# A change to a kernel

A Trainium2 kernel in Tile. Each change is traced through the code before it is run; then its result is given, and at the end why.

## The reference

~~~python
import jax, jax.numpy as jnp
from jax import lax
import numpy as np
D_MODEL = 1024
BATCH = 1
SEQ = 512
DEPTH = 2
GRID_W = 64
CTX_LEN = 256
N_MIXERS = 2
N_POOL_GROUPS = 4
POOL_WINDOWS = (2, 4, 8, 16)
POOL_GROUP_DIM = D_MODEL // N_POOL_GROUPS
HEAD_DIM = 128
N_Q_HEADS = D_MODEL // HEAD_DIM
N_KV_HEADS = 2
Q_PER_KV = N_Q_HEADS // N_KV_HEADS
QKV_DIM = (N_Q_HEADS + 2 * N_KV_HEADS) * HEAD_DIM
ROPE_THETA = 10000.0
Q_BLOCK = 128
D_FF = 4 * D_MODEL
N_MOD = 6
EPS = 1e-6
N_POOL_LAYERS = (DEPTH + 1) // 2
N_ATTN_LAYERS = DEPTH // 2
kernel_name = 'hybrid_pool_attn_dit_block'
def rms_norm(x, g):
    xf = x.astype(jnp.float32)
    y = xf * lax.rsqrt(jnp.mean(xf * xf, axis=-1, keepdims=True) + EPS)
    return (y * g.astype(jnp.float32)).astype(x.dtype)
def ada_mods(cond, w, b):
    m = (jax.nn.silu(cond) @ w + b)[..., None, :]
    return jnp.split(m, N_MOD, axis=-1)
def modulate(h, shift, scale):
    return h * (1.0 + scale) + shift
def pool_mixer(h, w_pool, pool_scale):
    B, L, D = h.shape
    t = jnp.arange(L)
    hf = h.astype(jnp.float32)
    cs = jnp.concatenate([jnp.zeros((B, 1, D), jnp.float32), jnp.cumsum(hf, axis=1)], axis=1)
    outs = []
    for g, w in enumerate(POOL_WINDOWS):
        sl = slice(g * POOL_GROUP_DIM, (g + 1) * POOL_GROUP_DIM)
        lo = jnp.clip(t - w // 2, 0, L)
        hi = jnp.clip(t + w - w // 2, 0, L)
        csg = cs[..., sl]
        cnt = (hi - lo).astype(jnp.float32)[:, None]
        mean = (jnp.take(csg, hi, axis=1) - jnp.take(csg, lo, axis=1)) / cnt
        diff = (mean - hf[..., sl]).astype(h.dtype)
        outs.append(diff @ w_pool[g])
    return jnp.concatenate(outs, axis=-1) * pool_scale
def axial_rope_tables(L):
    rows = L // GRID_W
    row = jnp.broadcast_to(jnp.arange(rows)[:, None], (rows, GRID_W)).reshape(L).astype(jnp.float32)
    col = jnp.broadcast_to(jnp.arange(GRID_W)[None, :], (rows, GRID_W)).reshape(L).astype(jnp.float32)
    half = HEAD_DIM // 2
    inv_freq = jnp.power(jnp.float32(ROPE_THETA), -jnp.arange(0, half, 2, dtype=jnp.float32) / half)
    ang_r = row[:, None] * inv_freq
    ang_c = col[:, None] * inv_freq
    return (jnp.cos(ang_r)[:, None, :], jnp.sin(ang_r)[:, None, :],
            jnp.cos(ang_c)[:, None, :], jnp.sin(ang_c)[:, None, :])
def _rotate(x, cos, sin):
    x1, x2 = jnp.split(x, 2, axis=-1)
    return jnp.concatenate([x1 * cos - x2 * sin, x2 * cos + x1 * sin], axis=-1)
def apply_axial_rope(x, tables):
    cr, sr, cc, sc = tables
    xf = x.astype(jnp.float32)
    half = HEAD_DIM // 2
    out = jnp.concatenate([_rotate(xf[..., :half], cr, sr), _rotate(xf[..., half:], cc, sc)], axis=-1)
    return out.astype(x.dtype)
def qkv_project(h, w_qkv, g_q, g_k):
    B, L, _ = h.shape
    qkv = h @ w_qkv
    q = qkv[..., :N_Q_HEADS * HEAD_DIM].reshape(B, L, N_Q_HEADS, HEAD_DIM)
    k = qkv[..., N_Q_HEADS * HEAD_DIM:(N_Q_HEADS + N_KV_HEADS) * HEAD_DIM].reshape(B, L, N_KV_HEADS, HEAD_DIM)
    v = qkv[..., (N_Q_HEADS + N_KV_HEADS) * HEAD_DIM:].reshape(B, L, N_KV_HEADS, HEAD_DIM)
    return rms_norm(q, g_q), rms_norm(k, g_k), v
def attend(q, k, v):
    s = jnp.einsum('bqhgd,bkhd->bhgqk', q, k).astype(jnp.float32) * (HEAD_DIM ** -0.5)
    p = jax.nn.softmax(s, axis=-1).astype(v.dtype)
    return jnp.einsum('bhgqk,bkhd->bqhgd', p, v)
def attention_mixer(h_lat, h_ctx, w_qkv, g_q, g_k, w_o, need_ctx_out):
    B, L, D = h_lat.shape
    C = h_ctx.shape[1]
    tables = axial_rope_tables(L)
    q_l, k_l, v_l = qkv_project(h_lat, w_qkv, g_q, g_k)
    q_l = apply_axial_rope(q_l, tables)
    k_l = apply_axial_rope(k_l, tables)
    q_c, k_c, v_c = qkv_project(h_ctx, w_qkv, g_q, g_k)
    k_all = jnp.concatenate([k_c, k_l], axis=1)
    v_all = jnp.concatenate([v_c, v_l], axis=1)
    nb = L // Q_BLOCK
    qb = q_l.reshape(B, nb, Q_BLOCK, N_KV_HEADS, Q_PER_KV, HEAD_DIM).transpose(1, 0, 2, 3, 4, 5)
    o_blocks = lax.map(lambda qblk: attend(qblk, k_all, v_all), qb)
    o_lat = o_blocks.transpose(1, 0, 2, 3, 4, 5).reshape(B, L, D) @ w_o
    o_ctx = None
    if need_ctx_out:
        qc = q_c.reshape(B, C, N_KV_HEADS, Q_PER_KV, HEAD_DIM)
        o_ctx = attend(qc, k_c, v_c).reshape(B, C, D) @ w_o
    return o_lat, o_ctx
def sq_relu_mlp(h, w_in, w_out):
    return jnp.square(jax.nn.relu(h @ w_in)) @ w_out
def setup_inputs(seed: int = 0) -> dict:
    key = jax.random.key(seed)
    ks = jax.random.split(key, 20)
    f32 = jnp.float32
    nrm = lambda k, shape: jax.random.normal(k, shape, f32)
    gain = lambda k, shape: 1.0 + 0.05 * nrm(k, shape)
    return {
        'x': nrm(ks[0], (BATCH, SEQ, D_MODEL)),
        'c': nrm(ks[1], (BATCH, D_MODEL)),
        'ctx': nrm(ks[2], (BATCH, CTX_LEN, D_MODEL)),
        'c_ctx': nrm(ks[3], (D_MODEL,)),
        'w_ada': nrm(ks[4], (DEPTH, D_MODEL, N_MOD * D_MODEL)) * (0.5 * D_MODEL ** -0.5),
        'b_ada': 0.01 * nrm(ks[5], (DEPTH, N_MOD * D_MODEL)),
        'g_mix_pre': gain(ks[6], (DEPTH, D_MODEL)),
        'g_mix_post': gain(ks[7], (DEPTH, D_MODEL)),
        'g_mlp_pre': gain(ks[8], (DEPTH, D_MODEL)),
        'g_mlp_post': gain(ks[9], (DEPTH, D_MODEL)),
        'w_pool': nrm(ks[10], (N_POOL_LAYERS, N_POOL_GROUPS, POOL_GROUP_DIM, POOL_GROUP_DIM)) * POOL_GROUP_DIM ** -0.5,
        'pool_scale': 1.0 + 0.1 * nrm(ks[11], (N_POOL_LAYERS, D_MODEL)),
        'w_qkv': nrm(ks[12], (N_ATTN_LAYERS, D_MODEL, QKV_DIM)) * D_MODEL ** -0.5,
        'g_q': gain(ks[13], (N_ATTN_LAYERS, HEAD_DIM)),
        'g_k': gain(ks[14], (N_ATTN_LAYERS, HEAD_DIM)),
        'w_o': nrm(ks[15], (N_ATTN_LAYERS, D_MODEL, D_MODEL)) * D_MODEL ** -0.5,
        'w_mlp_in': nrm(ks[16], (DEPTH, D_MODEL, D_FF)) * D_MODEL ** -0.5,
        'w_mlp_out': nrm(ks[17], (DEPTH, D_FF, D_MODEL)) * D_FF ** -0.5,
    }
def reference(x, c, ctx, c_ctx, w_ada, b_ada, g_mix_pre, g_mix_post, g_mlp_pre, g_mlp_post,
              w_pool, pool_scale, w_qkv, g_q, g_k, w_o, w_mlp_in, w_mlp_out):
    for i in range(DEPTH):
        last = i == DEPTH - 1
        j = i // N_MIXERS
        sh1, sc1, gt1, sh2, sc2, gt2 = ada_mods(c, w_ada[i], b_ada[i])
        csh1, csc1, cgt1, csh2, csc2, cgt2 = ada_mods(c_ctx, w_ada[i], b_ada[i])
        h_lat = modulate(rms_norm(x, g_mix_pre[i]), sh1, sc1)
        h_ctx = modulate(rms_norm(ctx, g_mix_pre[i]), csh1, csc1)
        if i % N_MIXERS == 0:
            y_lat = pool_mixer(h_lat, w_pool[j], pool_scale[j])
            y_ctx = None if last else pool_mixer(h_ctx, w_pool[j], pool_scale[j])
        else:
            y_lat, y_ctx = attention_mixer(h_lat, h_ctx, w_qkv[j], g_q[j], g_k[j], w_o[j], not last)
        x = x + gt1 * rms_norm(y_lat, g_mix_post[i])
        m_lat = sq_relu_mlp(modulate(rms_norm(x, g_mlp_pre[i]), sh2, sc2), w_mlp_in[i], w_mlp_out[i])
        x = x + gt2 * rms_norm(m_lat, g_mlp_post[i])
        if not last:
            ctx = ctx + cgt1 * rms_norm(y_ctx, g_mix_post[i])
            m_ctx = sq_relu_mlp(modulate(rms_norm(ctx, g_mlp_pre[i]), csh2, csc2), w_mlp_in[i], w_mlp_out[i])
            ctx = ctx + cgt2 * rms_norm(m_ctx, g_mlp_post[i])
    return x
_drawn_inputs = setup_inputs
def setup_inputs(seed=0):
    import zlib
    import numpy as np
    out = dict(_drawn_inputs(seed))
    spreads = {}
    factors = {'g_mix_pre': 3.306, 'g_mix_post': 2.891, 'g_mlp_post': 2.846, 'g_q': 8.0, 'g_k': 8.0}
    for name, (base, spread) in spreads.items():
        noise = np.random.default_rng([zlib.crc32(name.encode()), seed]).standard_normal(out[name].shape)
        drawn = base * np.exp(spread * noise) if base else spread * noise
        out[name] = __import__('jax').numpy.asarray(drawn.astype(out[name].dtype))
    for name, factor in factors.items():
        out[name] = (out[name] * factor).astype(out[name].dtype)
    return out
~~~

## The kernel

This version passes the check below. Parts that the changes do not touch are left out, as marked.

~~~python
from contextlib import ExitStack
import numpy as np
import concourse.bass as bass
from concourse import mybir
from concourse._compat import with_exitstack
from concourse.masks import make_identity
F32 = mybir.dt.float32
F32R = mybir.dt.float32r
BF16 = mybir.dt.bfloat16
AF = mybir.ActivationFunctionType
ALU = mybir.AluOpType
AX = mybir.AxisListType
PSUM = bass.MemoryType.PSUM
P = 128
D = 1024
KT = D // P
LAT = 512
CTX = 256
TOK = LAT + CTX
NL = LAT // P
NT = TOK // P
FF = 4096
NG = FF // 256
HD = 128
NQ = 8
NKV = 2
EPS = 1e-6
HALO = 8
BW = P + 2 * HALO
SEGS = ((0, LAT), (LAT, CTX))
SH1, SC1, GT1, SH2, SC2, GT2 = range(6)
NSPLIT = 4
TC_OPTS = dict(schedule_with_timeline_sim=True)
class Steps:
    def __init__(self):
        self.items = []
    def at(self, t, fn, *args):
        self.items.append((t, len(self.items), fn, args))
    def run(self):
        for _, _, fn, args in sorted(self.items, key=lambda z: z[:2]):
            fn(*args)
@with_exitstack
def backbone(ctx: ExitStack, tc, x, c, ctx_in, c_ctx, w_ada, b_ada, g_mix_pre, g_mix_post,
# ... lines 44 to 47 left out
    const = ctx.enter_context(tc.tile_pool(name="const", bufs=1))
    small = ctx.enter_context(tc.tile_pool(name="small", bufs=8))
    rawp = ctx.enter_context(tc.tile_pool(name="rawp", bufs=3))
    tmp = ctx.enter_context(tc.tile_pool(name="tmp", bufs=3))
    psA = ctx.enter_context(tc.tile_pool(name="psA", bufs=2, space=PSUM))
    psB = ctx.enter_context(tc.tile_pool(name="psB", bufs=4, space=PSUM))
    xr = const.tile([P, NT, D], F32, name="xr")
    acc = const.tile([P, NT * D], F32, name="acc")
    gate = const.tile([P, 2, D], F32, name="gate")
    ident = const.tile([P, P], F32, name="ident")
    cols = const.tile([P, 128], F32, name="cols")
    gpc = const.tile([P, 32], F32, name="gpc")
    cond = const.tile([P, KT, 32], F32, name="cond")
    sel = const.tile([P, 32], F32, name="sel")
    mods = [const.tile([P, 48, 2], F32, name=f"mods{i}") for i in range(2)]
    avec = [[const.tile([P, KT, 2], F32, name=f"avec{i}{s}") for s in range(2)] for i in range(2)]
    nhalf = const.tile([P, 4], F32, name="nhalf")
    junk = const.tile([P, D], BF16, name="junk")
    grow = const.tile([P, 2, HD], F32, name="grow")
    ra = const.tile([P, 2 * KT * TOK], F32R, name="ra")
    rb = const.tile([P, 18432], F32R, name="rb")
    unit = [rb[:, 6144 + 4096 * i: 6144 + 4096 * (i + 1)] for i in range(3)]
    hH = ra[:, 0:KT * TOK].rearrange("p (k n) -> p k n", n=TOK)
    hL = ra[:, KT * TOK:].rearrange("p (k n) -> p k n", n=TOK)
    accv = acc.rearrange("p (t n) -> p t n", n=D)
    def raw_load(src, width):
        t = rawp.tile([P, 2048], F32, tag="raw", name="raw")
        sy.dma_start(t.rearrange("p (a b) -> p a b", b=width), src)
        return t
    def work_tile():
        return tmp.tile([P, D], F32, tag="t", name="work")
    def sm_tile(tag):
        return small.tile([P, 8], F32, tag=tag, name=tag, bufs=2 if tag == "gc" else 8)
    def split(raw, hi, lo, pin=False):
        a = sc.copy(hi, raw)
        b = ve.tensor_tensor(out=lo, in0=raw, in1=hi, op=ALU.subtract)
        if pin:
            tc.keep_in_program_order(a)
            tc.keep_in_program_order(b)
    class Ring:
        def __init__(self, slots):
            self.slots, self.n = slots, 0
        def load(self, src, width, pin=False, wait=None):
            raw = raw_load(src, width)
            s = self.slots[self.n % len(self.slots)]
            self.n += 1
            hi, lo = s[:, 0:2048], s[:, 2048:4096]
            if wait is None:
                split(raw, hi, lo, pin)
            else:
                wait.append((raw, hi, lo))
            f = lambda a: a.rearrange("p (k n) -> p k n", n=width)
            return f(hi), f(lo)
    def mean_square(src, ss):
        sc.activation(junk[:, 0:src.shape[-1]], src, AF.Square, scale=float(D) ** -0.5, accum_out=ss)
    def rstd(ss, parts):
        ms, r = sm_tile("ms"), sm_tile("rs")
        gp.tensor_scalar(out=ms[:, 0:1], in0=ss[:, 0:1], scalar1=EPS if parts == 1 else ss[:, 1:2],
                         scalar2=None if parts == 1 else EPS, op0=ALU.add,
                         op1=ALU.bypass if parts == 1 else ALU.add)
        gp.tensor_tensor(out=r[:, 0:1], in0=ms[:, 0:1], in1=nhalf[:, 0:1], op=ALU.pow)
        return r
    def row_rstd(src):
        ss = sm_tile("ss")
        mean_square(src, ss[:, 0:1])
        return rstd(ss, 1)
# ... lines 114 to 137 left out
    pp = psB.tile([P, 512], F32, tag="b", name="pp")
# ... lines 139 to 146 left out
    def ada_mm(i, m, j):
        raw = raw_load(w_ada[i, :, m * D + j * 256: m * D + (j + 1) * 256]
                       .rearrange("(k p) n -> p k n", p=P), 256).rearrange("p (k n) -> p k n", n=256)
        ps = psB.tile([P, 512], F32, tag="b", name="psada")
        for k in range(KT):
            q = 32 * (k % 4)
            te.matmul(ps[q:q + 32, 0:256], cond[:, k, :], raw[:, k, :], start=(k < 4), stop=(k >= 4))
        rows = small.tile([P, 256], F32, tag="rows", name="rows", bufs=3)
        ve.transpose(rows, ps[:, 0:256])
        rowsd[i, m, j] = ps, rows
    def ada_turn(ps, parts, nc_):
        for a in range(4):
            te.matmul(ps[32 * a:32 * a + 32, :].rearrange("p (b c) -> p c b", c=nc_), sel, parts[:, a],
                      start=True, stop=True)
    def ada_sel(i, m, j):
        ps, rows = rowsd.pop((i, m, j))
        ada_turn(ps[:, 256:260], rows.rearrange("p (b a x) -> p a x b", a=4, x=32)[:, :, 0:2, :], 2)
        ada_out(i, m, j, ps[:, 256:260], 2)
    def ada_out(i, m, j, ps, nc_):
        at = m * KT + 2 * j
        ve.tensor_tensor(out=mods[i][:, at:at + 2, 0:nc_], in0=ps.rearrange("p (b c) -> p b c", c=nc_),
                         in1=cols[:, i * 48 + at: i * 48 + at + 2].unsqueeze(2).broadcast_to([P, 2, nc_]),
                         op=ALU.add)
        if m in (SC1, SC2):
            s = 0 if m == SC1 else 1
            g0 = 96 + s * 16 + i * KT + 2 * j
            ve.scalar_tensor_tensor(out=avec[i][s][:, 2 * j:2 * j + 2, 0:nc_], in0=mods[i][:, at:at + 2, 0:nc_],
                                    scalar=1.0,
                                    in1=cols[:, g0:g0 + 2].unsqueeze(2).broadcast_to([P, 2, nc_]),
                                    op0=ALU.add, op1=ALU.mult)
    def ada_sum(i, m, j, nc_):
# ... lines 178 to 180 left out
        for c in range(nc_):
            r = small.tile([P, 256], F32, tag="rows", name="rows", bufs=3)
            z = ve.tensor_scalar(out=r, in0=raw[:, 0, :], scalar1=cond[:, 0, c:c + 1], scalar2=None, op0=ALU.mult)
            rows.append(r)
            tc.keep_in_program_order(z)
        for k in range(1, KT):
# ... lines 187 to 191 left out
        s = small.tile([P, 2, 8], F32, tag="part", name="part", bufs=2)
        ve.tensor_reduce(out=s[:, 0:nc_, :], in_=raw[:, 0:nc_, :].rearrange("p c (g q) -> p c g q", q=32),
                         axis=AX.X, op=ALU.add)
        rowsd[i, m, j] = s, nc_
    def ada_fin(i, m, j):
        part, nc_ = rowsd.pop((i, m, j))
        ps = psB.tile([P, 512], F32, tag="b", name="psada")
        ada_turn(ps[:, 0:2 * nc_], part[:, 0:nc_, :].rearrange("p c (b a) -> p a c b", a=4), nc_)
        ada_out(i, m, j, ps[:, 0:2 * nc_], nc_)
    def ada_at(st, t, i, m, j, gap=1.5):
        st.at(t, ada_mm, i, m, j)
        st.at(t + gap, ada_sel, i, m, j)
    def gate_rows(i, m, ci):
        gc = sm_tile("gc")
        g0 = (0 if m == GT1 else 16) + i * KT
        ve.tensor_tensor(out=gc, in0=mods[i][:, m * KT:(m + 1) * KT, ci], in1=gpc[:, g0:g0 + KT],
                         op=ALU.mult)
        for h in range(2):
            ps = psB.tile([P, 512], F32, tag="b", name="psg")
            for k in range(4):
                te.matmul(ps[:, k * P:(k + 1) * P], gc[:, 4 * h + k:4 * h + k + 1].broadcast_to([P, P]), ident,
                          start=True, stop=True)
            sc.copy(gate[:, ci, 512 * h:512 * h + 512], ps)
    def gated(t, dst, src, n0, n1):
        ve.tensor_tensor(out=dst[:, n0:n1], in0=src, in1=gate[:, 0 if t < NL else 1, n0:n1], op=ALU.mult)
    def residual(t, y, n0=0, n1=D):
        ve.scalar_tensor_tensor(out=xr[:, t, n0:n1], in0=y[:, n0:n1], scalar=rs[t][:, 0:1],
                                in1=xr[:, t, n0:n1], op0=ALU.mult, op1=ALU.add)
    def scaled(dst, t, r):
        ve.tensor_scalar(out=dst, in0=xr[:, t, :], scalar1=r[:, 0:1], scalar2=None, op0=ALU.mult)
    def modulated_pair(t, i, s, hi, lo, works, wide, fine):
        ci = 0 if t < NL else 1
        sh = (SH1, SH2)[s] * KT
        sl = slice(t * P, (t + 2) * P)
        pss = []
        for q in range(4):
            if not wide:
                ps = psB.tile([P, 2, 256], F32, tag="b", name="psx")
            elif q % 2 == 0:
                both = psA.tile([P, 4, 256], F32, tag="a", name="psx")
            if wide:
                ps = both[:, 2 * (q % 2):2 * (q % 2) + 2, :]
            for kk in range(2):
                k = 2 * q + kk
                for u in range(2):
# ... lines 237 to 257 left out
    def xT_psum(k):
        ps = psA.tile([P, 2, 512], F32, tag="a", name="psx")
        for t in range(NT):
            q, o = divmod(t, NL)
            te.transpose(ps[:, q, o * P:(o + 1) * P], accv[:, t, k * P:(k + 1) * P], ident)
        return ps
# ... lines 264 to 272 left out
    def mean_psum(k):
        g = k // 2
        ps = psA.tile([P, 2, 512], F32, tag="a", name="psm")
        for q, n in ((0, NL), (1, NT - NL)):
            te.matmul(ps[:, q, 0:n * P], zero[:, 0:P], zero[:, 0:n * P], start=True, stop=False)
            for i in range(n):
# ... lines 279 to 282 left out
                te.matmul(ps[:, q, lo:hi], accv[:, q * NL + i, k * P:(k + 1) * P],
                          bands[:, v, g, c0:c0 + hi - lo], start=False, stop=(i == n - 1))
        return ps
    wk, rs, mix, yg, first = {}, {}, {}, {}, []
    def rows_a(t):
        rs[t] = row_rstd(xr[:, t, :])
    def rows_b(t):
        scaled(accv[:, t, :], t, rs[t])
    def centred(k):
        pm, px = mean_psum(k), xT_psum(k)
        wm, wh = work_tile(), work_tile()
        for ci, (t0, ln) in enumerate(SEGS):
            sa = avec[0][0][:, k, ci:ci + 1]
            b = mods[0][:, SH1 * KT + k, ci:ci + 1]
            sc.activation(wm[:, t0:t0 + ln], pm[:, ci, 0:ln], AF.Identity, scale=sa, bias=b)
            if ci:
                sc.activation(wh[:, t0:t0 + ln], px[:, ci, 0:ln], AF.Identity, scale=sa, bias=b)
            else:
                ve.tensor_scalar(out=wh[:, t0:t0 + ln], in0=px[:, ci, 0:ln], scalar1=sa, scalar2=b,
                             op0=ALU.mult, op1=ALU.add)
        wm = wm[:, 0:TOK]
        ve.tensor_tensor(out=wm, in0=wm, in1=wh[:, 0:TOK], op=ALU.subtract)
        sc.copy(hH[:, k, :], wm)
        wk[k] = wm
    def centred_lo(k):
        ve.tensor_tensor(out=hL[:, k, :], in0=wk[k], in1=hH[:, k, :], op=ALU.subtract)
    wpH, wpL = rb[:, 0:2048], rb[:, 2048:4096]
    wp3H = wpH.rearrange("p (k n) -> p k n", n=256)
    wp3L = wpL.rearrange("p (k n) -> p k n", n=256)
    def pool_weights():
        wraw = raw_load(w_pool[0].rearrange("g (k p) n -> p (g k) n", p=P), 256)
        pscale = rawp.tile([P, 2048], F32, tag="raw", name="pscale")[:, 0:D]
        sy.dma_start(pscale, pool_scale[0].partition_broadcast(P))
        w4 = wraw.rearrange("p (g k n) -> p g k n", k=2, n=256)
        ve.tensor_tensor(out=w4, in0=w4, in1=pscale.rearrange("p (g n) -> p g n", n=256).unsqueeze(2)
                         .broadcast_to([P, 4, 2, 256]), op=ALU.mult)
        split(wraw, wpH, wpL)
    def pool_a(t):
        sl = slice(t * P, (t + 1) * P)
        pp_ = psA.tile([P, 2, 512], F32, tag="a", name="pspool")
        pss = [pp_[:, 0, :], pp_[:, 1, :]]
        for g in range(4):
            seq = [(a, b, k) for k in (2 * g, 2 * g + 1) for a, b in ((hH, wp3H), (hH, wp3L), (hL, wp3H))]
            for n, (a, b, k) in enumerate(seq):
                te.matmul(pss[g // 2][:, (g % 2) * 256:(g % 2 + 1) * 256], a[:, k, sl], b[:, k, :],
                          start=(n == 0), stop=(n == len(seq) - 1))
        mix[t] = pss
    def pool_ms(t):
        pss = mix[t]
        ss = sm_tile("ss")
        for q in range(2):
            mean_square(pss[q], ss[:, q:q + 1])
        rs[t] = rstd(ss, 2)
    def pool_b(t):
        for q in range(2):
            gated(t, accv[:, t, :], mix[t][q], 512 * q, 512 * q + 512)
    def norm_r(t):
        residual(t, yg.pop(t, accv[:, t, :]))
    def norm_s(t):
        rs[t] = row_rstd(xr[:, t, :])
    def norm_c(t, act=False):
        if act:
            sc.activation(accv[:, t, :], xr[:, t, :], AF.Copy, scale=rs[t][:, 0:1])
        else:
            scaled(accv[:, t, :], t, rs[t])
    def norm_pair(t, i, s, hi, lo, wide=True, fine=False):
        modulated_pair(t, i, s, hi, lo, [accv[:, t, :], accv[:, t + 1, :]], wide, fine)
    def chunks0(g):
        if g == 0:
            return [[(1, 0, 512, 256)], [(0, 0, 0, 256)], [(0, 256, 256, 256)]], [(0, 1, 512, 0), (1, 1, 256, 512)]
        return [[(0, 0, 0, 384), (1, 0, 384, 384)]], [(0, 2, 384, 0)]
    def chunks1(g):
        if g == 0:
            return [[(0, 0, 0, 256)], [(1, 0, 256, 256)]], [(0, 2, 256, 0)]
        return [[(0, 0, 0, 512)]], [(0, 1, 512, 0)]
    CHUNKS = {TOK: chunks0, LAT: chunks1}
    hids1 = [(rb[:, 4096:5120], rb[:, 5120:6144]), (rb[:, 0:1024], rb[:, 1024:2048])]
    hids0 = [(rb[:, 3072 * b:3072 * b + 1536], rb[:, 3072 * b + 1536:3072 * b + 3072]) for b in range(2)]
    class Inner:
        def __init__(self, g, w, aH, aL, hid, chunks_of, ntok):
            self.w, self.a, self.ntok = w, (aH, aL), ntok
            self.hid = [z.rearrange("p (f n) -> p f n", n=ntok) for z in hid]
            self.chunks, self.pieces = chunks_of(g)
            self.ps = {}
        def part(self, c, f):
            (wH, wL), (aH, aL) = self.w, self.a
            if f not in self.ps:
                self.ps[f] = psA.tile([P, 2, 512], F32, tag="a", name="psin")
            ps, fs = self.ps[f], slice(f * P, (f + 1) * P)
            for k in range(KT):
                for n, (w, a) in enumerate(((wH, aH), (wH, aL), (wL, aH))):
                    for bank, o, t0, ln in self.chunks[c]:
                        te.matmul(ps[:, bank, o:o + ln], w[:, k, fs], a[:, k, t0:t0 + ln],
                                  start=(k == 0 and n == 0), stop=(k == KT - 1 and n == 2))
        def square(self, f):
# ... lines 378 to 385 left out
            ve.tensor_tensor(out=lo[:, f, :], in0=q, in1=hi[:, f, :], op=ALU.subtract)
        def run(self, between=None):
            for f in range(2):
                for c in range(len(self.chunks)):
                    self.part(c, f)
                if f and between:
                    between()
                self.square(f)
    ring = Ring(unit)
    def w_in(i, g, rg, pin=False, wait=None):
        return rg.load(w_mlp_in[i, :, g * 256:(g + 1) * 256].rearrange("(k p) n -> p k n", p=P), 256, pin, wait)
    def w_out(i, g, rg, pin=False):
        return rg.load(w_mlp_out[i, g * 256:(g + 1) * 256, :].rearrange("(k p) n -> p k n", p=P), D, pin)
    st = Steps()
    for t in range(NT):
        st.at(4 + 1.5 * t, rows_a, t)
        st.at(5.6 + 1.5 * t, rows_b, t)
    A = lambda u: 17.3 + 2.92 * u
    for u in range(8):
        ada_at(st, A(u), 0, (SC1, SH1)[u % 2], u // 2)
    for k in range(KT):
        st.at(22 + 4.1 * k, centred, k)
        st.at(22 + 4.1 * k + 2.5, centred_lo, k)
    st.at(A(8), pool_weights)
    for j in range(4):
        ada_at(st, A(9 + j), 0, GT1, j)
    for u in range(8):
        ada_at(st, A(13 + u), 0, (SC2, SH2)[u % 2], u // 2)
    st.at(A(20.5), lambda: first.append(Inner(0, w_in(0, 0, ring), hH, hL, hids0[0], chunks0, TOK)))
    T = 4.4
    st.at(55.5, gate_rows, 0, GT1, 1)
    st.at(58.5, gate_rows, 0, GT1, 0)
    order = (4, 5, 0, 1, 2, 3)
    for n, t in enumerate(order):
        b = 55 + T * n
        st.at(b, pool_a, t)
        st.at(b + 0.8 * T, pool_ms, t)
        st.at(b + 0.85 * T, pool_b, t)
        st.at(b + 1.3 * T, norm_r, t)
        st.at(b + 1.9 * T, norm_s, t)
        st.at(b + 2.4 * T, norm_c, t, False)
        if t % 2:
            st.at(max(b + 2.6 * T, 78.5 + n), norm_pair, t - 1, 0, 1, hH, hL, False, n == 5)
    for c in range(2):
        for f in range(2):
            st.at(88 + 3 * c + f, lambda *a: first[0].part(*a), c, f)
    st.run()
    def mlp(i, inner, rg, hids, order, extra, mid, last, before_last):
        aH, aL = inner.a
        ntok = inner.ntok
        tiles = ntok // P
        pso = {}
        def out_mm(parts, t):
            ts_ = slice(t * P, (t + 1) * P)
            pss = [psB.tile([P, 512], F32, tag="b", name="pso") for _ in range(2)]
            seq = [(a, f, w) for (_, (hi, lo), (wH, wL)) in parts for f in range(2)
                   for a, w in ((hi, wH), (hi, wL), (lo, wH))]
            order = [(n, h) for n in range(len(seq)) for h in range(2)]
            if len(parts) > 1:
                order.sort(key=lambda z: (z[0] >= 9, z[1]))
            for n, h in order:
                a, f, w = seq[n]
                te.matmul(pss[h], a[:, f, ts_], w[:, f, 512 * h:512 * h + 512],
                          start=(n == 0), stop=(n == len(seq) - 1))
            pso[t] = pss
        def out_ev(parts, t):
            pss = pso[t]
            for h in range(2):
                d = accv[:, t, 512 * h:512 * h + 512]
                if parts[0][0] == 0:
                    ve.tensor_copy(d, pss[h])
                else:
                    ve.tensor_tensor(out=d, in0=d, in1=pss[h], op=ALU.add)
        wo_, wi = w_out(i, 0, rg, True), w_in(i, 1, rg, True)
        for f in range(2):
            if len(inner.chunks) > 1:
                inner.part(len(inner.chunks) - 1, f)
            inner.square(f)
        for g in range(NG - 1):
            if g:
                wo_, wi = w_out(i, g, rg, g < 2), w_in(i, g + 1, rg, g < 2)
            part = (g, inner.hid, wo_)
            if g == NG - 2:
                wo_ = w_out(i, NG - 1, rg)
            extra(g)
            inner = Inner(g + 1, wi, aH, aL, hids[(g + 1) % len(hids)], CHUNKS[ntok], ntok)
            inner.run((lambda: mid(g)) if g < NG - 2 else None)
            if g < NG - 2:
                for t in range(tiles):
                    out_mm([part], t)
                    out_ev([part], t)
        parts = [part, (NG - 1, inner.hid, wo_)]
        before_last()
        st = Steps()
        for n, t in enumerate(order):
            st.at(5.2 * n, out_mm, parts, t)
            st.at(5.2 * n + 5.2, out_ev, parts, t)
            last(st, n, t)
        st.run()
    dual = [(0, GT2, j, 2) for j in range(4)] + [(1, m, j, 2) for j in range(4) for m in (SC1, SH1)]
    lone = [(1, m, j, 1) for m in (GT1, SC2, SH2, GT2) for j in range(4)]
    due = {0: [], 1: []}
    def ada_step(slot, kinds):
        for u in due[slot]:
            ada_fin(*u[:3])
        due[slot] = [kinds.pop(0)] if kinds else []
        for u in due[slot]:
            ada_sum(*u)
    def mid0(g):
        ada_step(1, lone)
    def extra0(g):
        ada_step(0, dual or lone)
        if g == NG - 2:
            ada_step(1, [])
        if g == 2:
            sc.activation(junk[:, 0:1], nhalf[:, 0:1], AF.Exp)
        if g == 6:
            gate_rows(0, GT2, 0)
            gate_rows(0, GT2, 1)
    kTH = rb[:, 0:1536].rearrange("p (h n) -> p h n", n=TOK)
    kTL = rb[:, 1536:3072].rearrange("p (h n) -> p h n", n=TOK)
    vH = rb[:, 3072:4608].rearrange("p (t n) -> p t n", n=256)
    vL = rb[:, 4608:6144].rearrange("p (t n) -> p t n", n=256)
    q32 = acc[:, 0:NL * D].rearrange("p (t n) -> p t n", n=D)
    tabs = acc[:, 4 * D:6 * D].rearrange("p (w s t n) -> p w s t n", w=2, s=2, t=NL)
    swap = lambda a, o: a.rearrange("p (h o d) -> p h o d", o=2, d=32)[:, :, o, :]
    def rope_tables():
        ropes = rope.rearrange("s (t p) n -> p s t n", p=P)
        for w in range(2):
            for s in range(2):
                sy.dma_start(tabs[:, w, s], ropes[:, s])
        for w in (1, 0):
            g = grow[:, w, :]
            ve.tensor_tensor(out=tabs[:, w, 0], in0=tabs[:, w, 0],
                             in1=g.unsqueeze(1).broadcast_to([P, NL, HD]), op=ALU.mult)
            for o in range(2):
                d = tabs[:, w, 1].rearrange("p t (h o d) -> p t h o d", o=2, d=32)[:, :, :, o, :]
                ve.tensor_tensor(out=d, in0=d, in1=swap(g, 1 - o).unsqueeze(1).broadcast_to([P, NL, 2, 32]),
                                 op=ALU.mult)
    b3 = lambda a: a.rearrange("p (h d) -> p h d", d=HD)
    def project(t, ws):
        ps = psB.tile([P, 512], F32, tag="b", name="psq")
        sl = slice(t * P, (t + 1) * P)
        for k in range(KT):
            wH, wL = ws[k // 4]
            for n, (a, w) in enumerate(((hH, wH), (hH, wL), (hL, wH))):
                te.matmul(ps, a[:, k, sl], w[:, k % 4, :], start=(k == 0 and n == 0),
                          stop=(k == KT - 1 and n == 2))
        return ps
    def head_rstd(ps, nh):
        ss, ms, r = sm_tile("ss"), sm_tile("ms"), sm_tile("rs")
        for h in range(nh):
            sc.activation(junk[:, 0:HD], ps[:, h * HD:(h + 1) * HD], AF.Square, accum_out=ss[:, h:h + 1])
        gp.tensor_scalar(out=ms[:, 0:nh], in0=ss[:, 0:nh], scalar1=1.0 / HD, scalar2=EPS, op0=ALU.mult, op1=ALU.add)
        gp.tensor_tensor(out=r[:, 0:nh], in0=ms[:, 0:nh], in1=nhalf[:, 0:nh], op=ALU.pow)
        return r
    def head_norm(ps, r, nh, w, t, out_):
        n = nh * HD
        kn = work_tile()
        a = kn[:, 0:n]
        ve.tensor_tensor(out=b3(a), in0=b3(ps[:, 0:n]), in1=r[:, 0:nh].unsqueeze(2).broadcast_to([P, nh, HD]),
                         op=ALU.mult)
        if t >= NL:
            ve.tensor_tensor(out=b3(out_), in0=b3(a), in1=grow[:, w, :].unsqueeze(1).broadcast_to([P, nh, HD]),
                             op=ALU.mult)
            return
        b = kn[:, 512:512 + n]
        for o in range(2):
            s4 = lambda z, q: z.rearrange("p (h e o d) -> p h e o d", e=2, o=2, d=32)[:, :, :, q, :]
            ve.tensor_tensor(out=s4(b, o), in0=s4(a, 1 - o),
                             in1=swap(tabs[:, w, 1, t, :], o).unsqueeze(1).broadcast_to([P, nh, 2, 32]),
                             op=ALU.mult)
        ve.tensor_tensor(out=b3(a), in0=b3(a), in1=tabs[:, w, 0, t, :].unsqueeze(1).broadcast_to([P, nh, HD]),
                         op=ALU.mult)
        ve.tensor_tensor(out=out_, in0=a, in1=b, op=ALU.add)
    chunks, qring, raw0 = {}, [], []
    def w_chunk(ch, kk, wait=None, pin=False):
        chunks.setdefault(ch, []).append(
            qring[0].load(w_qkv[0, 512 * kk:512 * kk + 512, 512 * ch:512 * ch + 512]
                      .rearrange("(k p) n -> p k n", p=P), 512, pin, wait))
    pj = {}
    def norm_a(t):
        ss = sm_tile("ss")
        for h in range(2):
            mean_square(accv[:, t, 512 * h:512 * h + 512], ss[:, h:h + 1])
        rs[t] = rstd(ss, 2)
    def norm_g(t):
        yg[t] = work_tile()
        for h in range(2):
            hs = slice(512 * h, 512 * h + 512)
            gated(t, yg[t], accv[:, t, hs], 512 * h, 512 * h + 512)
    def kv_a(t):
        pj[t] = project(t, chunks[2])
    def kv_e(t):
        ps = pj[t]
        sc.copy(vH[:, t, :], ps[:, 256:512])
        ve.tensor_tensor(out=vL[:, t, :], in0=ps[:, 256:512], in1=vH[:, t, :], op=ALU.subtract)
        pj[t] = ps, head_rstd(ps, NKV)
    def kv_b(t):
        ps, r = pj[t]
        kf = xr[:, 4, 256 * (t % 4):256 * (t % 4) + 256]
        head_norm(ps, r, NKV, 1, t, kf)
        pj[t] = kf
    def kv_c(t):
        kf = pj[t]
        pk = psB.tile([P, 512], F32, tag="b", name="pk")
        for h in range(NKV):
            te.transpose(pk[:, h * P:(h + 1) * P], kf[:, h * HD:(h + 1) * HD], ident)
        pk3 = pk[:, 0:256].rearrange("p (h n) -> p h n", n=P)
        sl = slice(t * P, (t + 1) * P)
        sc.copy(kTH[:, :, sl], pk3)
        ve.tensor_tensor(out=kTL[:, :, sl], in0=pk3, in1=kTH[:, :, sl], op=ALU.subtract)
    def q_a(ch, t):
        pj[ch, t] = project(t, chunks[ch])
    def q_e(ch, t):
        ps = pj[ch, t]
        pj[ch, t] = ps, head_rstd(ps, 4)
    def q_b(ch, t):
        ps, r = pj[ch, t]
        head_norm(ps, r, 4, 0, t, q32[:, t, 512 * ch:512 * ch + 512])
    def last0(st, n, t):
        b = 5.2 * n
        st.at(b + 5.2, norm_a, t)
        st.at(b + 5.4, norm_g, t)
        st.at(b + 8.8, norm_r, t)
        st.at(b + 10, norm_s, t)
        st.at(b + 12, norm_c, t, True)
        if n % 2:
            st.at(b + 13, norm_pair, t - 1, 1, 0, hH, hL)
        if n == 1:
            st.at(b + 13.2, rope_tables)
        b = (31.4, 36.6, 41.8, 47.0, 55, 60.2)[n]
        st.at(b, kv_a, t)
        st.at(b + 5.2, kv_e, t)
        st.at(b + 5.5, kv_b, t)
        st.at(b + 13.5, kv_c, t)
        if t < NL:
            for ch in range(2):
                c = 66 + 5.2 * (t + 4 * ch)
                st.at(c, q_a, ch, t)
                st.at(c + 5.2, q_e, ch, t)
                st.at(c + 5.5, q_b, ch, t)
        if n == 5:
            st.at(5.5, lambda: split(*raw0[0], True))
            st.at(31.3, w_chunk, 2, 1)
            st.at(52, w_chunk, 0, 0, None, True)
            st.at(61, w_chunk, 0, 1, None, True)
            st.at(61.1, w_chunk, 1, 0, None, True)
            st.at(83, w_chunk, 1, 1, None, True)
            attention(st, 102.5, 2.7)
            output(st, 102.5 + 2.7 * 36.6)
    def before0():
        qring.append(Ring([unit[0], unit[2], unit[1]]))
        w_chunk(2, 0, raw0)
    sy.dma_start(grow[:, 0, :], g_q[0].partition_broadcast(P))
    sy.dma_start(grow[:, 1, :], g_k[0].partition_broadcast(P))
    ve.tensor_scalar(out=grow[:, 0, :], in0=grow[:, 0, :], scalar1=float(HD) ** -0.5, scalar2=None, op0=ALU.mult)
    oH = ra[:, 0:4096].rearrange("p (h n) -> p h n", n=LAT)
    oL = ra[:, 4096:8192].rearrange("p (h n) -> p h n", n=LAT)
    qTs = [(z[:, 0:512], z[:, 512:1024]) for z in (unit[0][:, 0:1024], unit[0][:, 1024:2048],
                                                    unit[1][:, 3072:4096], unit[2][:, 3072:4096])]
    qbuf = lambda h: qTs[h if h < 2 else 2 + h % 2]
    pTH = unit[2][:, 0:NT * LAT].rearrange("p (s n) -> p s n", n=LAT)
    pTL = unit[1][:, 0:NT * LAT].rearrange("p (s n) -> p s n", n=LAT)
    pbuf = [xr[:, 4, 0:TOK], xr[:, 5, 0:TOK], acc[:, 4 * D:4 * D + TOK], acc[:, 5 * D:5 * D + TOK]]
    aring = Ring([ra[:, 8192:12288], unit[0], unit[1], unit[2]])
    def wo_unit(ch, kk, wait=None):
        return aring.load(w_o[0, 512 * kk:512 * kk + 512, 512 * ch:512 * ch + 512]
                          .rearrange("(k p) n -> p k n", p=P), 512, True, wait)
    steps = [(h, t) for h in range(NQ) for t in range(NL)]
    smx = {}
    def q_head(h):
        qH, qL = qbuf(h)
        pq = psB.tile([P, 512], F32, tag="b", name="pq")
        for t in range(NL):
            te.transpose(pq[:, t * P:(t + 1) * P], q32[:, t, h * HD:(h + 1) * HD], ident)
        sc.copy(qH, pq)
        ve.tensor_tensor(out=qL, in0=pq, in1=qH, op=ALU.subtract)
    def s_scores(i):
# ... lines 665 to 667 left out
        ps = psA.tile([P, 2, 512], F32, tag="a", name="pss")
# ... lines 669 to 673 left out
        v = ps[:, :, 0:384]
        sm = sm_tile("sm")
        ve.tensor_reduce(out=sm[:, 0:1], in_=v, axis=AX.XY, op=ALU.max, negate=True)
        sc.activation(pbuf[i % 4].rearrange("p (c n) -> p c n", n=384), v, AF.Exp, bias=sm[:, 0:1],
                      accum_out=sm[:, 1:2])
        smx[i] = sm
    def s_norm(i):
        sm, p = smx[i], pbuf[i % 4]
        ve.reciprocal(sm[:, 2:3], sm[:, 1:2])
        if i % NSPLIT:
            ve.tensor_scalar(out=p, in0=p, scalar1=sm[:, 2:3], scalar2=None, op0=ALU.mult)
        else:
            sc.activation(p, p, AF.Copy, scale=sm[:, 2:3])
    def s_turn(i):
        _, t = steps[i]
        sl = slice(t * P, (t + 1) * P)
        p = pbuf[i % 4]
        for b in range(2):
            ps = psB.tile([P, 3, P], F32, tag="b", name="pspt")
# ... lines 693 to 698 left out
    def s_values(i):
# ... lines 700 to 704 left out
        po = psB.tile([P, 512], F32, tag="b", name="po")
# ... lines 706 to 710 left out
        ve.tensor_tensor(out=oL[:, h, qs], in0=po[:, 0:256], in1=oH[:, h, qs], op=ALU.subtract)
    wo = {0: [], 1: []}
    h1H = ra[:, 8192:12288].rearrange("p (k n) -> p k n", n=LAT)
    h1L = unit[0].rearrange("p (k n) -> p k n", n=LAT)
    y1 = acc[:, 0:NL * D].rearrange("p (t n) -> p t n", n=D)
    ss1, ps1 = {}, {}
    early, ring1 = Ring([rb[:, 0:4096]]), Ring([ra[:, 0:4096], ra[:, 4096:8192], unit[1], unit[2]])
    def attn_mm(ch, t):
        sl = slice(t * P, (t + 1) * P)
        ps = psB.tile([P, 512], F32, tag="b", name="psy")
        for k in range(KT):
            wH, wL = wo[ch][k // 4]
            for n, (a, w) in enumerate(((oH, wH), (oH, wL), (oL, wH))):
                te.matmul(ps, a[:, k, sl], w[:, k % 4, :], start=(k == 0 and n == 0),
                          stop=(k == KT - 1 and n == 2))
        ps1[t] = ps
    def attn_ev(ch, t):
        ps = ps1[t]
        if ch == 0:
            ss1[t] = sm_tile("ss")
        gated(t, y1[:, t, :], ps, 512 * ch, 512 * ch + 512)
        mean_square(ps, ss1[t][:, ch:ch + 1])
        if ch:
            rs[t] = rstd(ss1[t], 2)
    first1 = []
    def attention(st, base, unit_t):
        at = lambda i, fn, *args: st.at(base + unit_t * i, fn, *args)
        for i, (h, t) in enumerate(steps):
            if t == 0:
                at(i - 2 + (h == 1), q_head, h)
            at(i + 0.2, s_scores, i)
            at(i + 1.3, s_norm, i)
            at(i + 3.1, s_turn, i)
            if t % 2:
                at(i + 5.2, s_values, i)
        at(7, lambda: wo[0].append(wo_unit(0, 0)))
        at(12, lambda: wo[0].append(wo_unit(0, 1)))
        raws = []
        for kk in range(2):
            at(24 + kk, lambda kk: wo[1].append(wo_unit(1, kk, raws)), kk)
        at(36.4, lambda: [split(*z) for z in raws])
        at(36.5, gate_rows, 1, GT1, 0)
    def output(st, base):
        at = lambda i, fn, *args: st.at(base + i, fn, *args)
        for n, (ch, t) in enumerate(((0, 0), (0, 1), (1, 0), (0, 2), (1, 1), (0, 3), (1, 2), (1, 3))):
            b = 5.2 * n
            at(b, attn_mm, ch, t)
            at(b + 5.2, attn_ev, ch, t)
            if ch:
                at(b + 6.5, norm_r, t)
                at(b + 7.5, norm_s, t)
                at(b + 10, norm_c, t, False)
                if t % 2:
                    at(36.3 if t == 1 else b + 11, norm_pair, t - 1, 1, 1, h1H, h1L, t == 1, t == 3)
        for f in range(2):
            at(41 + f, lambda *a: first1[0].part(*a), 0, f)
        raws = []
        at(20, lambda: first1.append(Inner(0, w_in(1, 0, early, False, raws), h1H, h1L, hids1[0], chunks1, LAT)))
        at(32, lambda: split(*raws[0]))
    def fin_b(t):
        y = yg.pop(t)
        for h in range(2):
            residual(t, y, 512 * h, 512 * h + 512)
            sy.dma_start(out[0, t * P:(t + 1) * P, 512 * h:512 * h + 512], xr[:, t, 512 * h:512 * h + 512])
    def last1(st, n, t):
        st.at(5.2 * n + 5.3, norm_a, t)
        st.at(5.2 * n + 5.4, norm_g, t)
        st.at(5.2 * n + 7.8, fin_b, t)
    mlp(0, first[0], ring, hids0, (4, 5, 0, 1, 2, 3), extra0, mid0, last0, before0)
    mlp(1, first1[0], ring1, hids1, range(NL), lambda g: gate_rows(1, GT2, 0) if g == 3 else None, lambda g: None, last1, lambda: None)
_INS = ["x", "c", "ctx", "c_ctx", "w_ada", "b_ada", "g_mix_pre", "g_mix_post", "g_mlp_pre", "g_mlp_post",
        "w_pool", "pool_scale", "w_qkv", "g_q", "g_k", "w_o", "w_mlp_in", "w_mlp_out"]
def _rope_tables():
    half = HD // 2
    t = np.arange(LAT)
    inv = np.power(np.float32(10000.0), -np.arange(0, half, 2, dtype=np.float32) / np.float32(half)).astype(np.float32)
    parts = []
    for pos in (t // 64, t % 64):
        ang = pos.astype(np.float32)[:, None] * inv
        parts.append((np.cos(ang.astype(np.float64)), np.sin(ang.astype(np.float64))))
    cs = np.concatenate([parts[0][0], parts[0][0], parts[1][0], parts[1][0]], axis=1)
    sn = np.concatenate([-parts[0][1], parts[0][1], -parts[1][1], parts[1][1]], axis=1)
    return np.stack([cs, sn]).astype(np.float32)
# ... lines 794 to 808 left out
def kernel(**inputs):
# ... lines 810 to 816 left out
    args = [nc.dram_tensor(n, a.shape, mybir.dt.from_np(a.dtype), kind="ExternalInput").ap()
            for n, a in arrays.items()]
    res = nc.dram_tensor("out_0", (1, LAT, D), F32, kind="ExternalOutput").ap()
# ... lines 820 to 824 left out
~~~

## The check

Each version is built for the chip and then run in the instruction-level simulator with its race detector on. The run must end, and the outputs must be finite and agree with the reference within bounds. A version can fail by a data race, a semaphore race, a deadlock, NaN or inf, wrong values, a read of memory that it has not written, or a refusal by the build. The simulator fills memory that was never written with NaN and refuses most reads of bytes that still belong to an earlier tile. Tile gives a tile its slot at its first write; tiles of one tag take their slots in the order in which the code first writes them, while other ready work may be reordered; a deadlock over slots is found when the kernel is built. The race detector takes semaphore waits and drains, with what follows from them, as order. Queue order serves between TensorE's matmuls and transposes, except in the row-tile case below; on another engine it does not order a compute instruction's write after an earlier compute instruction's read, whatever the distance. It also counts as data races, when nothing orders them, two engines on one PSUM bank and 32-partition quadrant, reads included; two matmuls from different row tiles of one tiling mode into one bank and quadrant; and two Pool instructions in which different Q7 cores both read or both write the same 16 partitions, the cores being counted from each operand's start partition. A wait on an engine's compute instruction covers its earlier compute instructions. Most reads of SBUF or PSUM bytes last written under another tensor's name are refused, padding included.

## Change 1, to the kernel above

~~~diff
--- before.py
+++ after.py
@@ -29,7 +29,6 @@
 BW = P + 2 * HALO
 SEGS = ((0, LAT), (LAT, CTX))
 SH1, SC1, GT1, SH2, SC2, GT2 = range(6)
-NSPLIT = 4
 TC_OPTS = dict(schedule_with_timeline_sim=True)
 class Steps:
     def __init__(self):
@@ -198,9 +197,9 @@
         ps = psB.tile([P, 512], F32, tag="b", name="psada")
         ada_turn(ps[:, 0:2 * nc_], part[:, 0:nc_, :].rearrange("p c (b a) -> p a c b", a=4), nc_)
         ada_out(i, m, j, ps[:, 0:2 * nc_], nc_)
-    def ada_at(st, t, i, m, j, gap=1.5):
-        st.at(t, ada_mm, i, m, j)
-        st.at(t + gap, ada_sel, i, m, j)
+    def ada_at(st, t, i, m, j):
+        st.at(t[0], ada_mm, i, m, j)
+        st.at(t[0] + t[1], ada_sel, i, m, j)
     def gate_rows(i, m, ci):
         gc = sm_tile("gc")
         g0 = (0 if m == GT1 else 16) + i * KT
@@ -309,6 +308,7 @@
     wpH, wpL = rb[:, 0:2048], rb[:, 2048:4096]
     wp3H = wpH.rearrange("p (k n) -> p k n", n=256)
     wp3L = wpL.rearrange("p (k n) -> p k n", n=256)
+    pw = []
     def pool_weights():
         wraw = raw_load(w_pool[0].rearrange("g (k p) n -> p (g k) n", p=P), 256)
         pscale = rawp.tile([P, 2048], F32, tag="raw", name="pscale")[:, 0:D]
@@ -316,7 +316,7 @@
         w4 = wraw.rearrange("p (g k n) -> p g k n", k=2, n=256)
         ve.tensor_tensor(out=w4, in0=w4, in1=pscale.rearrange("p (g n) -> p g n", n=256).unsqueeze(2)
                          .broadcast_to([P, 4, 2, 256]), op=ALU.mult)
-        split(wraw, wpH, wpL)
+        pw.append((wraw, wpH, wpL))
     def pool_a(t):
         sl = slice(t * P, (t + 1) * P)
         pp_ = psA.tile([P, 2, 512], F32, tag="a", name="pspool")
@@ -398,37 +398,37 @@
         return rg.load(w_mlp_out[i, g * 256:(g + 1) * 256, :].rearrange("(k p) n -> p k n", p=P), D, pin)
     st = Steps()
     for t in range(NT):
-        st.at(4 + 1.5 * t, rows_a, t)
-        st.at(5.6 + 1.5 * t, rows_b, t)
-    A = lambda u: 17.3 + 2.92 * u
+        st.at([4, 5.5, 7, 8.5, 10, 11.5][t], rows_a, t)
+        st.at([5.6, 7.1, 8.6, 10.1, 11.6, 13.1][t], rows_b, t)
     for u in range(8):
-        ada_at(st, A(u), 0, (SC1, SH1)[u % 2], u // 2)
+        ada_at(st, [(17.3, 1.5), (20.22, 1.5), (23.14, 1.5), (26.06, 1.5), (28.98, 1.5), (31.9, 1.5), (34.82, 1.5), (37.74, 1.5)][u], 0, (SC1, SH1)[u % 2], u // 2)
     for k in range(KT):
-        st.at(22 + 4.1 * k, centred, k)
-        st.at(22 + 4.1 * k + 2.5, centred_lo, k)
-    st.at(A(8), pool_weights)
+        st.at([22, 26.1, 30.2, 34.3, 38.4, 42.5, 46.6, 50.7][k], centred, k)
+        st.at([24.5, 28.6, 32.7, 36.8, 40.9, 45, 49.1, 53.2][k], centred_lo, k)
+    st.at(40.66, pool_weights)
+    st.at(40.67, lambda: split(*pw[0]))
     for j in range(4):
-        ada_at(st, A(9 + j), 0, GT1, j)
+        ada_at(st, [(43.58, 1.5), (46.5, 1.5), (49.42, 1.5), (52.34, 1.5)][j], 0, GT1, j)
     for u in range(8):
-        ada_at(st, A(13 + u), 0, (SC2, SH2)[u % 2], u // 2)
-    st.at(A(20.5), lambda: first.append(Inner(0, w_in(0, 0, ring), hH, hL, hids0[0], chunks0, TOK)))
-    T = 4.4
+        ada_at(st, [(55.26, 1.5), (58.18, 1.5), (61.1, 1.5), (64.02, 1.5), (66.94, 1.5), (69.86, 1.5), (72.78, 1.5), (75.7, 1.5)][u], 0, (SC2, SH2)[u % 2], u // 2)
+    raws = []
+    st.at(77.16, lambda: first.append(Inner(0, w_in(0, 0, ring, False, raws), hH, hL, hids0[0], chunks0, TOK)))
+    st.at(77.17, lambda: split(*raws[0]))
     st.at(55.5, gate_rows, 0, GT1, 1)
     st.at(58.5, gate_rows, 0, GT1, 0)
     order = (4, 5, 0, 1, 2, 3)
     for n, t in enumerate(order):
-        b = 55 + T * n
-        st.at(b, pool_a, t)
-        st.at(b + 0.8 * T, pool_ms, t)
-        st.at(b + 0.85 * T, pool_b, t)
-        st.at(b + 1.3 * T, norm_r, t)
-        st.at(b + 1.9 * T, norm_s, t)
-        st.at(b + 2.4 * T, norm_c, t, False)
+        st.at([55, 59.4, 63.8, 68.2, 72.6, 77][n], pool_a, t)
+        st.at([58.52, 62.92, 67.32, 71.72, 76.12, 80.52][n], pool_ms, t)
+        st.at([58.74, 63.14, 67.54, 71.94, 76.34, 80.74][n], pool_b, t)
+        st.at([60.72, 65.12, 69.52, 73.92, 78.32, 82.72][n], norm_r, t)
+        st.at([63.36, 67.76, 72.16, 76.56, 80.96, 85.36][n], norm_s, t)
+        st.at([65.56, 69.96, 74.36, 78.76, 83.16, 87.56][n], norm_c, t, (False, False, False, False, False, False)[n])
         if t % 2:
-            st.at(max(b + 2.6 * T, 78.5 + n), norm_pair, t - 1, 0, 1, hH, hL, False, n == 5)
+            st.at([79.5, 81.5, 88.44][n // 2], norm_pair, t - 1, 0, 1, hH, hL, False, (False, False, True)[n // 2])
     for c in range(2):
         for f in range(2):
-            st.at(88 + 3 * c + f, lambda *a: first[0].part(*a), c, f)
+            st.at([88, 89, 91, 92][2 * c + f], lambda *a: first[0].part(*a), c, f)
     st.run()
     def mlp(i, inner, rg, hids, order, extra, mid, last, before_last):
         aH, aL = inner.a
@@ -509,11 +509,12 @@
     q32 = acc[:, 0:NL * D].rearrange("p (t n) -> p t n", n=D)
     tabs = acc[:, 4 * D:6 * D].rearrange("p (w s t n) -> p w s t n", w=2, s=2, t=NL)
     swap = lambda a, o: a.rearrange("p (h o d) -> p h o d", o=2, d=32)[:, :, o, :]
-    def rope_tables():
+    def rope_load():
         ropes = rope.rearrange("s (t p) n -> p s t n", p=P)
         for w in range(2):
             for s in range(2):
                 sy.dma_start(tabs[:, w, s], ropes[:, s])
+    def rope_tables():
         for w in (1, 0):
             g = grow[:, w, :]
             ve.tensor_tensor(out=tabs[:, w, 0], in0=tabs[:, w, 0],
@@ -604,34 +605,38 @@
         ps, r = pj[ch, t]
         head_norm(ps, r, 4, 0, t, q32[:, t, 512 * ch:512 * ch + 512])
     def last0(st, n, t):
-        b = 5.2 * n
-        st.at(b + 5.2, norm_a, t)
-        st.at(b + 5.4, norm_g, t)
-        st.at(b + 8.8, norm_r, t)
-        st.at(b + 10, norm_s, t)
-        st.at(b + 12, norm_c, t, True)
+        st.at([5.2, 10.4, 15.6, 20.8, 26, 31.2][n], norm_a, t)
+        st.at([5.4, 10.6, 15.8, 21, 26.2, 31.4][n], norm_g, t)
+        st.at([8.8, 14, 19.2, 24.4, 29.6, 34.8][n], norm_r, t)
+        st.at([10, 15.2, 20.4, 25.6, 30.8, 36][n], norm_s, t)
+        st.at([12, 17.2, 22.4, 27.6, 32.8, 38][n], norm_c, t, (True, True, True, True, True, True)[n])
         if n % 2:
-            st.at(b + 13, norm_pair, t - 1, 1, 0, hH, hL)
-        if n == 1:
-            st.at(b + 13.2, rope_tables)
-        b = (31.4, 36.6, 41.8, 47.0, 55, 60.2)[n]
-        st.at(b, kv_a, t)
-        st.at(b + 5.2, kv_e, t)
-        st.at(b + 5.5, kv_b, t)
-        st.at(b + 13.5, kv_c, t)
+            st.at([18.2, 28.6, 39][n // 2], norm_pair, t - 1, 1, 0, hH, hL, True, (False, False, False)[n // 2])
+        st.at([31.4, 36.6, 41.8, 47, 55, 60.2][n], kv_a, t)
+        st.at([36.6, 41.8, 47, 52.2, 60.2, 65.4][n], kv_e, t)
+        st.at([36.9, 42.1, 47.3, 52.5, 60.5, 65.7][n], kv_b, t)
+        st.at([44.9, 50.1, 55.3, 60.5, 68.5, 73.7][n], kv_c, t)
         if t < NL:
             for ch in range(2):
-                c = 66 + 5.2 * (t + 4 * ch)
-                st.at(c, q_a, ch, t)
-                st.at(c + 5.2, q_e, ch, t)
-                st.at(c + 5.5, q_b, ch, t)
+                c = t + 4 * ch
+                st.at([66, 71.2, 76.4, 81.6, 86.8, 92, 97.2, 102.4][c], q_a, ch, t)
+                st.at([71.2, 76.4, 81.6, 86.8, 92, 97.2, 102.4, 107.6][c], q_e, ch, t)
+                st.at([71.5, 76.7, 81.9, 87.1, 92.3, 97.5, 102.7, 107.9][c], q_b, ch, t)
         if n == 5:
+            st.at(18.4, rope_load)
+            st.at(18.4, rope_tables)
             st.at(5.5, lambda: split(*raw0[0], True))
-            st.at(31.3, w_chunk, 2, 1)
-            st.at(52, w_chunk, 0, 0, None, True)
-            st.at(61, w_chunk, 0, 1, None, True)
-            st.at(61.1, w_chunk, 1, 0, None, True)
-            st.at(83, w_chunk, 1, 1, None, True)
+            raws = []
+            st.at(31.3, w_chunk, 2, 1, raws)
+            st.at(31.3, lambda: split(*raws[0], False))
+            st.at(52, w_chunk, 0, 0, raws)
+            st.at(52.01, lambda: split(*raws[1], True))
+            st.at(61, w_chunk, 0, 1, raws)
+            st.at(61.01, lambda: split(*raws[2], True))
+            st.at(61.1, w_chunk, 1, 0, raws)
+            st.at(61.11, lambda: split(*raws[3], True))
+            st.at(83, w_chunk, 1, 1, raws)
+            st.at(83.01, lambda: split(*raws[4], True))
             attention(st, 102.5, 2.7)
             output(st, 102.5 + 2.7 * 36.6)
     def before0():
@@ -680,7 +685,7 @@
     def s_norm(i):
         sm, p = smx[i], pbuf[i % 4]
         ve.reciprocal(sm[:, 2:3], sm[:, 1:2])
-        if i % NSPLIT:
+        if (False,True,True,True,False,True,True,True,False,True,True,True,False,True,True,True,False,True,True,True,False,True,True,True,False,True,True,True,False,True,True,True)[i]:
             ve.tensor_scalar(out=p, in0=p, scalar1=sm[:, 2:3], scalar2=None, op0=ALU.mult)
         else:
             sc.activation(p, p, AF.Copy, scale=sm[:, 2:3])
@@ -737,7 +742,7 @@
         at = lambda i, fn, *args: st.at(base + unit_t * i, fn, *args)
         for i, (h, t) in enumerate(steps):
             if t == 0:
-                at(i - 2 + (h == 1), q_head, h)
+                at([-2, 3, 6, 10, 14, 18, 22, 26][h], q_head, h)
             at(i + 0.2, s_scores, i)
             at(i + 1.3, s_norm, i)
             at(i + 3.1, s_turn, i)
@@ -747,23 +752,24 @@
         at(12, lambda: wo[0].append(wo_unit(0, 1)))
         raws = []
         for kk in range(2):
-            at(24 + kk, lambda kk: wo[1].append(wo_unit(1, kk, raws)), kk)
-        at(36.4, lambda: [split(*z) for z in raws])
+            at((24, 25)[kk], lambda kk: wo[1].append(wo_unit(1, kk, raws)), kk)
+        at(36.4, lambda: split(*raws[0]))
+        at(36.41, lambda: split(*raws[1]))
         at(36.5, gate_rows, 1, GT1, 0)
     def output(st, base):
         at = lambda i, fn, *args: st.at(base + i, fn, *args)
         for n, (ch, t) in enumerate(((0, 0), (0, 1), (1, 0), (0, 2), (1, 1), (0, 3), (1, 2), (1, 3))):
             b = 5.2 * n
             at(b, attn_mm, ch, t)
-            at(b + 5.2, attn_ev, ch, t)
+            at([5.2, 10.4, 15.6, 20.8, 26, 31.2, 36.4, 41.6][n], attn_ev, ch, t)
             if ch:
-                at(b + 6.5, norm_r, t)
-                at(b + 7.5, norm_s, t)
-                at(b + 10, norm_c, t, False)
+                at([16.9, 27.3, 37.7, 42.9][t], norm_r, t)
+                at([17.9, 28.3, 38.7, 43.9][t], norm_s, t)
+                at([20.4, 30.8, 41.2, 46.4][t], norm_c, t, (False, False, False, False)[t])
                 if t % 2:
-                    at(36.3 if t == 1 else b + 11, norm_pair, t - 1, 1, 1, h1H, h1L, t == 1, t == 3)
+                    at(36.3 if t == 1 else 47.4, norm_pair, t - 1, 1, 1, h1H, h1L, t == 1, t == 3)
         for f in range(2):
-            at(41 + f, lambda *a: first1[0].part(*a), 0, f)
+            at((41, 42)[f], lambda *a: first1[0].part(*a), 0, f)
         raws = []
         at(20, lambda: first1.append(Inner(0, w_in(1, 0, early, False, raws), h1H, h1L, hids1[0], chunks1, LAT)))
         at(32, lambda: split(*raws[0]))
~~~

### Trace

1. Hunks in the diff's order.
   - `NSPLIT` is removed; `s_norm` is its only printed reader.
   - `ada_at` takes a (time, gap) pair; it touches psB tag "b" and tag "rows".
   - `pw` and a separate `split(*pw[0])` touch rb[0:4096] and tag "raw".
   - The first schedule becomes literal times, and the first `w_in` has a deferred split into unit[0].
   - `rope_tables` is divided into `rope_load` and `rope_tables` (acc columns 4D to 6D).
   - `last0` becomes literal times, with w_chunk splits deferred through `raws`.
   - `s_norm` reads a 32-entry tuple.
   - `attention` gets literal q_head times and two separate w_o splits.
   - `output` becomes literal times.

2. First schedule. A(u) = 17.3 + 2.92u gives A(7) = 37.74, A(8) = 40.66, A(9) = 43.58, A(13) = 55.26, A(20) = 75.7 and A(20.5) = 77.16; the literals agree. centred: k=0 22, k=4 38.4, k=7 50.7; centred_lo is 2.5 later. With T = 4.4, n=0 gives 58.52, 58.74, 60.72, 63.36, 65.56, and n=5 (b=77) gives 80.52, 80.74, 82.72, 85.36, 87.56. norm_pair: n=1 max(70.84, 79.5) = 79.5; n=3 max(79.64, 81.5) = 81.5; n=5 max(88.44, 83.5) = 88.44. The index `n // 2` takes 0, 1, 2. `part` at index 2c+f gives 88, 89, 91, 92. All match, and no producer and consumer here share a nominal time.

3. Deferred pool split. Could another step fall between 40.66 and 40.67? The neighbours are ada_sel at 39.24 and centred_lo at 40.9, so none does. `pw[0]` holds the scaled wraw, whose multiply is emitted earlier in `pool_weights`. The first reader of wpH is pool_a at 55.

4. Deferred first w_in. `w_in(0, 0, ring, False, raws)` reaches `wait.append((raw, hi, lo))`. The split is at 77.17, and the next step is ada_sel at 77.2. unit[0] is first read by `part` at 88. The outer `raws` is not rebound before `st.run()`, since later `raws` names are local to other functions. Closed.

5. rope. The old time was 5.2 + 13.2 = 18.4, and both new items are at 18.4 with rope_load inserted first. accv tiles 4 and 5 are read by norm_pair(4) at 18.2, ahead of the DMA writes into the same columns of acc. The next step is at 19.2. Order is unchanged.

6. w_chunk splits. The argument order is `(ch, kk, wait, pin)`, so `raws` lands in wait. Appends occur at 31.3, 52, 61, 61.1, 83, giving indices 0 to 4, matching the lambdas at 31.3 (inserted later), 52.01, 61.01, 61.11, 83.01. The pins False, True, True, True, True are as before. `raw0` remains separate. Each split precedes its users: kv_a at 31.4 reads both chunks of ch 2, q_a(0,0) at 66, q_a(1,0) at 86.8. Raw slots: every load's split comes directly after it.

7. Literal times in `last0` meet computed times in `mlp`. The unchanged code has `st.at(5.2 * n + 5.2, out_ev, parts, t)`; the old norm_a used `b + 5.2` with `b = 5.2 * n`, the identical float expression, and won its tie by insertion order after out_ev. Now norm_a uses `[5.2, 10.4, 15.6, 20.8, 26, 31.2][n]`. `Steps.run` sorts on `z[:2]`, so float time is compared before insertion index. Is each literal bit-equal to the computed value?
   - 5.2 has mantissa 0x14CCCCCCCCCCCD in units of 2^-50.
   - n=0: 0 + 5.2 is equal. n=1: 5.2 + 5.2 doubles exactly and equals literal 10.4.
   - n=2: 10.4 + 5.2 is three times that mantissa, 0x3E666666666667; in units of 2^-49 it is 0x1F333333333333.8, an exact tie. Round to even gives 0x1F333333333334. Literal 15.6 has 0x1F333333333333. The computed time is 15.600000000000001, later than 15.6.
   - n=3: 0x1F333333333334 + 0xA666666666666.8 = 0x2999999999999A.8, in 2^-48 units 0x14CCCCCCCCCCCD.4, which rounds to literal 20.8. Equal.
   - n=4: 20.8 + 5.2 gives 0x1A000000000000.4, which rounds to 26. Equal.
   - n=5: 26 + 5.2 gives 0x1F333333333333.4, which rounds to literal 31.2. Equal.
   So only n=2 differs.

8. Consequence at n=2. The call is `mlp(0, ..., (4, 5, 0, 1, 2, 3), ...)`, so n=2 is t=0. The emitted order is out_mm(0) at 10.4, norm_a(0) at 15.6, out_ev(0) at 15.600000000000001. norm_a runs `mean_square(accv[:, t, ...])`. out_ev is where `ve.tensor_tensor(out=d, in0=d, in1=pss[h], op=ALU.add)` adds groups 14 and 15, since `parts[0][0]` is 14. The mean square therefore covers groups 0 to 13 only. Could this become a race or a stale read instead? accv[0] was written under the same name by earlier out_ev calls, and the later add is an ordinary write after read that Tile orders. The read is legal and finite; it simply sees the partial sum.

9. Size of the error. norm_g(0) at 15.8 reads the complete accv, so only `rs[0]` is wrong. Fourteen of sixteen groups carry roughly 7/8 of the mean square, so rstd is about 7% too large for 128 tokens, and `residual` applies it to the MLP branch scaled by g_mlp_post (factor 2.846). The result enters norm_pair(0), then q, k, v of tokens 0 to 127 in layer 1. g_q and g_k are each scaled by 8, so logits are very large and a percent-level change in direction moves the softmax for all queries that see those keys. The deviation is far above the rounding of the hi/lo splits.

10. Remaining `last0` literals. norm_g, norm_r, norm_s and norm_c are separated from their producers by at least 0.2. kv_e and q_e follow their projections by 5.2; their near-ties are with the next projection, which uses another "b" tile. These carry no value dependence.

11. s_norm tuple: 32 entries, False at i = 0, 4, ..., 28, equal to `i % 4`. q_head: h=0 at -2, h=1 at 4-2+1 = 3, h=2 at 6, h=7 at 26. The w_o splits at 36.4 and 36.41 precede gate_rows at 36.5.

12. output. ch=1 has n = 2, 4, 6, 7, so norm_r is at 16.9, 27.3, 37.7, 42.9, norm_s at 17.9, 28.3, 38.7, 43.9, and norm_c at 20.4, 30.8, 41.2, 46.4; norm_pair(2) is at 36.4 + 11 = 47.4. attn_ev against the next attn_mm may tie differently, but they use different tiles. `last1` keeps 5.3 against 5.2, so its norm_a stays after out_ev.

13. Ranking. The only fault found is the float tie of step 7, certain because emission order fixes it on every schedule. It produces no race, no unwritten read and no cycle, only a norm over an incomplete sum. The forecast is finite but wrong outputs. Left-out bodies (square, s_scores, s_turn, s_values) do not bear on this.

Verdict before the run: it gives wrong values (chance of passing: 4 in 100).

### Result

The version gave wrong values.

~~~text
output 0 (1, 512, 1024): relative error 6.638e-02 (under 2e-2 is asked for); farthest at (0, 62, 287): 1.9100855588912964 for 5.851465225219727
~~~

## Trying a fix

Steps 7 and 8 found it. The farthest element, (0, 62, 287), is token 62 of tile t=0, the tile at n=2 whose literal 15.6 precedes 15.600000000000001. The repair must restore the tie with out_ev; sharing its expression does so for every n.

~~~diff
--- before.py
+++ after.py
@@ -606,5 +606,5 @@
         head_norm(ps, r, 4, 0, t, q32[:, t, 512 * ch:512 * ch + 512])
     def last0(st, n, t):
-        st.at([5.2, 10.4, 15.6, 20.8, 26, 31.2][n], norm_a, t)
+        st.at(5.2 * n + 5.2, norm_a, t)
         st.at([5.4, 10.6, 15.8, 21, 26.2, 31.4][n], norm_g, t)
         st.at([8.8, 14, 19.2, 24.4, 29.6, 34.8][n], norm_r, t)
~~~

Both items now carry the identical float time, and out_ev is inserted before last is called, so norm_a reads the complete accv for all six tiles. The other literals keep real gaps from their producers, and attn_ev against the next attn_mm uses different tiles. No tile, slot or count is added. The remaining risk is a second order change hidden by the wrong values, such as one in the deferred splits, and it looks small. Chance of passing: 95 in 100.

The patched version passed the check.

The run confirms the repair in the simulator; the patched version was not run on a chip. The patch cures the fault and gives up one literal row. "must restore the tie" is too strong: a literal between 15.600000000000001 and 15.8 also serves. "The other literals keep real gaps" is false at 18.4 and 31.3, where insertion order serves. No run tested the splits or the rope division alone.

## Why change 1 failed

`Steps.run` sorts by `z[:2]`, so insertion order counts only between bit-equal times. Before the change `norm_a` used `b + 5.2` with `b = 5.2 * n`, the same float as its producer's time in `mlp`, and the producer was inserted first. Tile orders accesses as they are emitted, so the early read is properly synchronised. The same program would give wrong values on a chip too (not run).

The trace in hindsight. The forecast was right. Steps 7 and 8 decided it and hold: the first rounded the six sums by hand, and the second turned the one unequal pair into an order of events.

Step 9 is an estimate: its 7% assumes groups of equal weight, and its path through the softmax was not run. The result bears out that the error is large enough to fail, since 6.638e-02 exceeds 2e-2. Step 6's "every load's split comes directly after it" holds for the five loads deferred in `last0` only: the split of `raw0` waits until 5.5, as it did before the change. The patched version alters only the `norm_a` times and passes. That supports what steps 2 to 6 and 10 to 12 say of the deferred splits, the rope division, the `s_norm` tuple and the output times, though no run tested any of them alone.

To carry over. When computed schedule times become literals under a sort on float time, evaluate in double precision the times of each dependent pair of steps that used to tie or nearly tie, a write that must follow a read included. Check that the sort still puts the step that must come first ahead: either its time is the smaller, or the times are bit-equal and it is inserted first.
